# A change to a kernel

A Trainium2 kernel in raw Bass. Each change is traced through the code before it is run; then its result is given, and at the end why.

## The inputs

From the reference program:

~~~python
D_MODEL = 1024
BATCH = 1
SEQ = 512
DEPTH = 2
CONF_WIDTH = 512
CONF_KERNEL = 31
SC_WIDTH = 512
SC_KERNEL = 3
MLA_HEADS = 8
QK_NOPE = 64
QK_ROPE = 32
V_HEAD = 64
Q_LORA = 384
KV_LORA = 256
MLA_WIDTH = MLA_HEADS * V_HEAD
ROPE_THETA = 10000.0
Q_BLOCK = 128
N_BRANCH = 3
LN_EPS = 1e-5
RMS_EPS = 1e-6
DEEPNORM_ALPHA = (2 * DEPTH) ** 0.25
DEEPNORM_BETA = (8 * DEPTH) ** -0.25
ADA_SCALE = 0.5
IN_SIZES = (2 * CONF_WIDTH, CONF_WIDTH, 3 * SC_WIDTH, SC_WIDTH, Q_LORA, KV_LORA, QK_ROPE, MLA_WIDTH, N_BRANCH * D_MODEL)
D_IN = 2 * CONF_WIDTH + CONF_WIDTH + 3 * SC_WIDTH + SC_WIDTH + Q_LORA + KV_LORA + QK_ROPE + MLA_WIDTH + N_BRANCH * D_MODEL
CTX_LEN = 256
GRID_W = 64
N_MIXERS = 2
EXPAND = 2
D_INNER = EXPAND * D_MODEL
MLSTM_HEADS = 4
MLSTM_HEAD_DIM = D_INNER // MLSTM_HEADS
CHUNK = 64
CONV_K = 3
FOURIER_GROUPS = 8
FOURIER_GROUP_DIM = D_INNER // FOURIER_GROUPS
N_MLSTM_LAYERS = (DEPTH + 1) // 2
N_FOURIER_LAYERS = DEPTH // 2
EPS = 1e-6
H = MLSTM_HEADS
def setup_inputs(seed=0):
    out = dict(first_inputs(seed))
    for name, value in second_inputs(seed + 1).items():
        if name != "x":
            out[name + "_2"] = value
    return out
def setup_inputs(seed=0):
    import zlib
    import numpy as np
    out = dict(_drawn_inputs(seed))
    spreads = {}
    factors = {'b_ada': 8.0,
     'conv_a_w': 2.808,
     'conv_a_b': 8.0,
     'ln_a_g': 8.0,
     'ln_a_b': 8.0,
     'q_norm_g': 8.0,
     'kv_norm_g': 8.0,
     'w_uq': 8.0,
     'w_ukv': 4.372,
     'w_c_out': 4.558,
     'm_conv_b_2': 3.446,
     'm_b_i_2': 8.0}
    for name, (base, spread) in spreads.items():
        noise = np.random.default_rng([zlib.crc32(name.encode()), seed]).standard_normal(out[name].shape)
        drawn = base * np.exp(spread * noise) if base else spread * noise
        out[name] = __import__('jax').numpy.asarray(drawn.astype(out[name].dtype))
    for name, factor in factors.items():
        out[name] = (out[name] * factor).astype(out[name].dtype)
    return out
~~~

## The kernel

This version passes the check below. Parts that the changes do not touch are left out, as marked.

~~~python
from contextlib import ExitStack
import numpy as np
import concourse.bass as bass
from concourse import mybir
F32 = mybir.dt.float32
F32R = mybir.dt.float32r
I32 = mybir.dt.int32
ACT = mybir.ActivationFunctionType
ALU = mybir.AluOpType
AX = mybir.AxisListType.X
D = 1024
KT = D // 128
S = 512
# ... lines 14 to 32 left out
FD = E2 // FG
HP = S // 2 + 2
EPS = 1e-6
BLK = 1024
RING = 3
Q_BANK = (0, 1, 4, 5)
KV_BANK = (3, 6)
U_TMP = (0, 1, 3)
ADA_PARTS = 3 * D // S
# ... lines 42 to 65 left out
NVEC = _at
class Count:
    def __init__(self, known):
        self.n, self.at, self.known = 0, {}, known
# ... lines 70 to 75 left out
    def also(self, *label):
        assert label not in self.at, label
        self.at[label] = self.n
    def when(self, *label):
        return self.known[label] if self.known is not None else 1
def program(nc, io, known):
    ctx = ExitStack()
    with ctx:
        base = (nc.sbuf_base + 63) // 64 * 64
        names = [0]
        def at(offset, shape, dtype=F32):
            names[0] += 1
            return nc.alloc_sbuf_tensor_at(f"t{names[0]}_{offset}", list(shape), dtype, offset=base + offset)
        def sem(name):
            return ctx.enter_context(nc.semaphore(name))
        KB = 1024
        R_H, R_U, R_W = 0, 16 * KB, 48 * KB
        R_ADA, R_L, R_B = 84 * KB, 92 * KB, 122 * KB
        R_T, R_Q, R_V, R_C = 138 * KB, 148 * KB, 180 * KB, 196 * KB
        T = 2 * KB
        x = at(R_H, [128, KT, S])
        uH, uL = at(R_U, [128, KT, S], F32R), at(R_U + 16 * KB, [128, KT, S], F32R)
        w_raw = [at(R_W + 4 * KB * i, [128, BLK]) for i in range(RING)]
        w_hi = [at(R_W + 4 * KB * (RING + i), [128, BLK], F32R) for i in range(RING)]
        w_lo = [at(R_W + 4 * KB * (2 * RING + i), [128, BLK], F32R) for i in range(RING)]
        ada_raw = [at(R_ADA + T * i, [128, S]) for i in range(2)]
        ada_row = at(136 * KB, [128, S])
        ada_first = [at(o * KB, [128, 2, S]) for o in (*range(92, 133, 4), *range(148, 164, 4), 144, *range(164, 196, 4))]
        q_lat, kv_lat = at(R_L, [128, 3, S]), at(R_L + 3 * T, [128, 2, S])
        qnH, qnL = at(R_L + 5 * T, [128, 3, S], F32R), at(R_L + 8 * T, [128, 3, S], F32R)
        knH, knL = at(R_L + 11 * T, [128, 2, S], F32R), at(R_L + 13 * T, [128, 2, S], F32R)
        PA = TAPS_A - 1
        a_pad, a_acc = at(R_L, [128, NA, PA + S]), at(R_L + 5 * T, [128, NA, S])
        aH, aL = at(R_L + 9 * T, [128, NA, S], F32R), at(R_L, [128, NA, S], F32R)
# ... lines 110 to 112 left out
        tmp = [at(R_T + T * i, [128, S]) for i in range(5)]
# ... lines 114 to 121 left out
        rope = at(R_C, [128, S])
        ident, mask, ones = (at(R_C + T + 512 * i, [128, 128]) for i in range(3))
        vec = at(R_C + 2 * T, [128, NVEC])
# ... lines 125 to 127 left out
        c_act = at(o_small + 128, [128, KT, 4])
        c_t = at(o_small + 256, [128, KT, 4])
        ada = at(o_small + 384, [128, 5, 3 * KT])
        o_small += 384 + 480 + 32
        eps_ln, eps_rms = at(o_small, [128, 1]), at(o_small + 32, [128, 1])
        scale1 = at(o_small + 64, [128, 2, KT])
# ... lines 134 to 136 left out
        ada_acc = [[at(o + T * k, [128, S]) for k in range(2)] for o in (R_ADA + 2 * T, o_small)]
        o_small += 2 * T
        assert base + o_small <= nc.sbuf_usable_end, o_small
        banks = [ctx.enter_context(nc.psum_tensor(f"bank{i}", [128, 512], F32)) for i in range(8)]
        x_park = nc.dram_tensor("x_park", [KT, 128, S], F32, kind="Internal").ap()
        pe_done, act_done, dve_done = sem("pe_done"), sem("act_done"), sem("dve_done")
# ... lines 143 to 151 stand in the diff
        ctx_x = at(100 * KB, [128, KT, CTX])
        ctx_tmp = [at((108 + i) * KB, [128, CTX]) for i in range(5)]
        kH, kL = at(124 * KB, [128, NC, SEQ], F32R), at(136 * KB, [128, NC, SEQ], F32R)
# ... lines 155 to 200 left out
        ctx_landed, dft_landed, mask_landed = sem("ctx_landed"), sem("dft_landed"), sem("mask_landed")
        xm_parked, xc_parked = ([sem(f"{n}_parked{i}") for i in range(2)] for n in ("xm", "xc"))
        s_parked, xc_low = sem("s_parked"), sem("xc_low")
        xm_back, xc_back, s_back = sem("xm_back"), sem("xc_back"), sem("s_back")
# ... lines 205 to 221 left out
        cp, ca, cd = (Count(known and known[i]) for i in range(3))
        p, a, d = cp.mark, ca.mark, cd.mark
        P, A, Dn = cp.when, ca.when, cd.when
        def V(name, l=0, j=0, n=1):
            return vec[:, VEC[name, l] + j:VEC[name, l] + j + n]
# ... lines 227 to 240 left out
        ADA_PAIR = [[(1, 0, 1), (3, 1, 4)], [(2, 1, 2), (2, 2, 3)]]
        ADA_STEPS = sorted([*range(12), *range(0, 12, 3)])
        def ada_block(l, g, n):
# ... lines 244 to 260 stand in the diff
            def load_two_groups(i, l, ahead=2):
                for j in range(24):
                    load_block(i * 24 + (PER_LAYER * l + j), j % RING)
                    for n in range(16):
                        k = ada_block(l, j // 12, n)
                        if ADA_STEPS[n] == j % 12 and (l == 0 or n % 2) and (ahead or k < 96 + 14):
                            sp.wait_ge(ada_sums, i * 32 + (96 * l + 16 * (j // 12) + n + 1))
                            sp.dma_start(ada_raw[k % 2][:], io["w_ada"][i * (32 if l == 0 else 16) + (48 + k + 2)])\
                                .then_inc(ada_landed[k % 2], 16)
            for l in range(L1):
                groups = ADA_PARTS // 2 - (l == L1 - 1)
                with sp.Fori(0, groups) as i:
# ... lines 273 to 276 left out
                with sp.Fori(24, last // RING) as i:
# ... lines 278 to 280 left out
        def _(pool):
            def low_part(b, slot):
                pool.wait_ge(weights_hi, b + 1)
                pool.tensor_tensor(w_lo[slot][:], w_raw[slot][:], w_hi[slot][:].bitcast(F32),
# ... lines 285 to 300 left out
        def _(act):
            split = [0]
            def split_to(n):
                while split[0] < min(n, NBLOCKS):
                    b = split[0]
                    act.wait_ge(raw_landed[b % RING], 16 * (b // RING + 1))
                    if b >= RING:
                        act.wait_ge(pe_done, P("block", b - RING))
# ... lines 309 to 335 stand in the diff
                    .then_inc(act_done, a(l, "y", j))
            def u_high(l, j):
                act.wait_ge(dve_done, Dn(l, "u", j))
                if l and j == 0:
                    act.wait_ge(pe_done, P("block", B_Y(l - 1) + 35))
                act.activation(uH[:, j, :], tmp[U_TMP[j % 3]][:], ACT.Copy).then_inc(act_done, a(l, "uH", j))
            def norm_squares(tiles, js, cols, label, tmp=tmp, ready=None):
                for j in js:
                    if ready:
                        act.wait_ge(*ready(j))
                    if j >= 2:
                        act.wait_ge(pe_done, P(*label, "sq", j - 2))
                    act.activation(tmp[j % 2][:, 0:cols], tiles[:, j, :], ACT.Square).then_inc(act_done, a(*label, "sq", j))
# ... lines 349 to 352 left out
            def norm_high(hi, j, cols, shift, label, tmp=tmp):
                act.wait_ge(dve_done, Dn(*label, "scaled", j))
                act.activation(hi[:, j, :], tmp[3 + j % 2][:, 0:cols], ACT.Identity, bias=shift).then_inc(act_done, a(*label, "uH", j))
            for l in range(L1):
                for j in range(KT):
                    if l:
                        layer_out(l - 1, j)
# ... lines 360 to 366 stand in the diff
                    for j in range(KT):
                        act.dma_start(x_park[j], x[:, j, :]).then_inc(x_parked, 16)
                def evac(dst, bank, label, step, func=ACT.Copy, **kw):
# ... lines 370 to 388 left out
                for j in range(3):
                    act.wait_ge(dve_done, Dn(l, "qn", j))
                    act.activation(qnH[:, j, :], q_lat[:, j, :], ACT.Copy).then_inc(act_done, a(l, "qnH", j))
# ... lines 392 to 395 left out
                for h in range(HEADS):
                    evac(qf[0:NOPE, h, :], banks[Q_BANK[h % 4]][0:NOPE, :], (l, "q", h), None)
                    if h == 2:
                        for j in range(2):
                            act.wait_ge(dve_done, Dn(l, "kn", j))
                            act.activation(knH[:, j, :], kv_lat[:, j, :], ACT.Copy).then_inc(act_done, a(l, "knH", j))
# ... lines 402 to 421 left out
                def probs_unit():
# ... lines 423 to 428 left out
                    act.activation(prob_t[:, u % 2, 0:n], banks[5][:, 0:n], ACT.Copy).then_inc(act_done, a(l, "probs_t", u))
                    unit[0] += 1
                def o_turn(i):
# ... lines 432 to 434 left out
                    act.activation(o_t[:, :, i * 128:(i + 1) * 128], banks[5][:].rearrange("p (c q) -> p c q", c=NA),
                                   ACT.Copy).then_inc(act_done, a(l, "o_t", i))
# ... lines 437 to 462 left out
                for j in range(NA):
                    for k, name in enumerate(("xb", "gc", "gb", "bg")):
                        def mid(j=j, k=k, name=name):
                            act.wait_ge(pe_done, P(l, name, j))
                            if name == "xb":
                                if j:
                                    act.wait_ge(dve_done, Dn(l, "bc", j - 1))
                                act.activation(tmp[2][:], banks[k % 2][:], ACT.Copy).then_inc(act_done, a(l, "xb", j))
# ... lines 471 to 479 left out
                    act.activation(bH[:, j, :], tmp[1][:], ACT.Copy).then_inc(act_done, a(l, "bH", j))
# ... lines 481 to 490 left out
                for j in range(NA):
# ... lines 492 to 503 left out
                    act.activation(cH[:, j, :], tmp[1][:], ACT.Copy, scale=0.5).then_inc(act_done, a(l, "cH", j))
# ... lines 505 to 709 left out
            act.dma_start(mask_b[:], io["anticausal"]).then_inc(mask_landed, 16)
            for h in range(MH):
# ... lines 712 to 715 left out
                for k in range(2):
                    act.wait_ge(pe_done, P("g_row", h, k))
                    act.activation(g_row[:, k, CTX:], banks[4 + k][:], ACT.Copy).then_inc(act_done, a())
                    act.activation(g_row[:, k, 0:CTX], banks[2 + k][:, 0:CTX], ACT.Copy).then_inc(act_done, a("g_row", h, k))
# ... lines 720 to 731 left out
                def values(tiles):
                    for t in tiles:
# ... lines 734 to 736 left out
                        act.activation(vH[:, t, :], banks[V_BANK[t]][:], ACT.Copy).then_inc(act_done, a("vH", h, t))
# ... lines 738 to 746 left out
                def turned(i):
# ... lines 748 to 750 left out
                    act.activation(ptH[:, 0:CTX], banks[2][:, 0:CTX], ACT.Copy).then_inc(act_done, a())
                    act.activation(ptH[:, CTX:], banks[3][:], ACT.Copy).then_inc(act_done, a("ptH", h, i))
                def y_high(c):
# ... lines 754 to 756 left out
                    act.activation(yH[:, c, :], t2[2 + c % 2][:], ACT.Copy, scale=0.25).then_inc(act_done, a("yH", h, c))
# ... lines 758 to 785 left out
                else:
                    act.wait_ge(pe_done, P("h_t", h, NC - 1))
                    act.dma_start(d_raw[:], io["dft"]).then_inc(dft_landed, 16)
                for j in range(KT):
                    if h == MH - 1 and j == 4:
                        act.wait_ge(dft_landed, 16)
                        act.activation(dft1H[:].rearrange("p k c -> p (k c)"), d_raw[:, 0:512], ACT.Copy).then_inc(act_done, a())
                        act.activation(dft2H[:].rearrange("p k c -> p (k c)"), d_raw[:, 512:], ACT.Copy).then_inc(act_done, a("dftH"))
# ... lines 794 to 800 left out
            def fu_evac(g):
                for c in range(2):
# ... lines 803 to 805 left out
                    act.activation(f_uH[:, c, :], banks[c][:], ACT.Copy).then_inc(act_done, a("f_uH", g, c))
                    split_to(B_FU(g) + c + 1 + RING)
            def fy_evac(g):
                for t in range(4):
# ... lines 810 to 812 left out
                    act.activation(f_yH[:, t, :], banks[F_BANK[t % 3]][:, 0:256], ACT.Copy).then_inc(act_done, a("f_yH", g, t))
            def fz_evac(g):
# ... lines 815 to 817 left out
                act.activation(f_b[:], banks[5][:, 0:HP], ACT.Copy, scale=V("not_first")).then_inc(act_done, a("f_b", g))
# ... lines 819 to 824 left out
            def fy_high(g):
                for c in range(2):
                    act.wait_ge(dve_done, Dn("fy", g, c))
                    act.activation(fyH[:, 2 * g + c, :], f_s[c][:], ACT.Copy, scale=0.5).then_inc(act_done, a("fyH", g, c))
# ... lines 829 to 840 left out
            norm_squares(x, range(KT), S, ("nf",), (f_s[0], f_s[1], f_rstd), ready=lambda j: (dve_done, Dn("x3", j)))
            norm_std(S, KT, ("nf",), (f_s[0], f_s[1], f_rstd))
            for j in range(KT):
                act.wait_ge(dve_done, Dn("out", j))
                act.dma_start(io["out"][j], x[:, j, :]).then_inc(out_stored, 16)
            act.wait_ge(out_stored, 16 * KT)
        @block.vector
        def _(dve):
            def wd(*label):
                dve.wait_ge(dve_done, Dn(*label) if label else cd.n)
            def wa(*label):
                dve.wait_ge(act_done, A(*label))
            def wp(*label):
                dve.wait_ge(pe_done, P(*label))
            def low(dst, src, hi, *label):
                dve.tensor_tensor(dst, src, hi.bitcast(F32), ALU.subtract).then_inc(dve_done, d(*label))
            def twice_sigmoid_times(dst, tanh, by, *label):
                dve.scalar_tensor_tensor(dst, tanh, 1.0, by, ALU.add, ALU.mult).then_inc(dve_done, d(*label))
            def low_of(scale, dst, src, hi, *label):
                dve.scalar_tensor_tensor(dst, src, scale, hi.bitcast(F32), ALU.mult, ALU.subtract).then_inc(dve_done, d(*label))
            dve.memset(ones[:], 1.0).then_inc(dve_done, d())
            dve.memset(eps_ln[:], LN_EPS).then_inc(dve_done, d())
            dve.memset(eps_rms[:], RMS_EPS).then_inc(dve_done, d("consts"))
            wa("c_tanh")
# ... lines 865 to 876 stand in the diff
                    else:
                        wd()
                        dve.scalar_tensor_tensor(acc[:], src, c, acc[:], ALU.mult, ALU.add).then_inc(dve_done, d())
                cd.also("ada_first", part)
            def ada_out(row, bias, first, n, at=0):
                dve.tensor_tensor(ada[:, row, first:first + n], banks[7][:, at + first:at + first + n],
                                  V("b_ada", bias, first, n), ALU.add).then_inc(dve_done, d())
            made = [0]
            def products(block):
                l, at = divmod(block, PER_LAYER)
                while made[0] < 16 * ADA_PARTS * (l + 1):
                    g, n = divmod(made[0] - 16 * ADA_PARTS * l, 16)
                    if 12 * g + ADA_STEPS[n] > at:
                        break
                    k = ada_block(l, g, n)
                    which, tile = (n // 8, n % 8) if l == 0 else (n % 2, n // 2)
                    _, col, _ = ADA_PAIR[l][which]
# ... lines 894 to 900 stand in the diff
                        dve.scalar_tensor_tensor(acc[:], src[:], c, acc[:], ALU.mult, ALU.add).then_inc(ada_sums, 1)
                    made[0] += 1
            r_freq, r_phase, r_quarter, r_sign = (V("rope", 0, i)[64:128, :] for i in range(4))
            def scaled_vectors():
                for l in range(L1):
                    for name, n in (("conv_a_w", NA * TAPS_A), ("conv_b_w", NA * TAPS_B)):
                        dve.tensor_scalar(V(name, l, 0, n), V(name, l, 0, n), 0.5, None, ALU.mult).then_inc(dve_done, d())
                for name, n, by in (("m_conv_w", 16 * 9, 0.5), ("m_conv_b", 16, 0.5), ("m_skip", 16, 2.0)):
# ... lines 909 to 916 stand in the diff
                dve.tensor_scalar(turn, ang, 1.0 / (2.0 * np.pi), r_phase, ALU.mult, ALU.add).then_inc(dve_done, d())
                magic = 12582912.0
                for c in (magic, -magic):
                    wd()
                    dve.tensor_scalar(turn, turn, c, None, ALU.add).then_inc(dve_done, d())
                for c in TWO_PI_PARTS:
                    wd()
                    dve.scalar_tensor_tensor(ang, turn, -c, ang, ALU.mult, ALU.add).then_inc(dve_done, d())
                wd()
# ... lines 926 to 944 stand in the diff
                wd()
                dve.tensor_tensor(scale1[:, 1, :], scale1[:, 0, :], V("norm_g", 0, KT * g, KT), ALU.mult).then_inc(dve_done, d())
# ... lines 947 to 950 left out
            def norm_parts(tiles, hi, lo, js, cols, shift, label, tmp=tmp):
                def low_part(j):
                    wa(*label, "uH", j)
                    dve.scalar_tensor_tensor(lo[:, j, :], tmp[3 + j % 2][:, 0:cols], shift(j), hi[:, j, :].bitcast(F32),
                                             ALU.add, ALU.subtract).then_inc(dve_done, d(*label, "uL", j))
                for j in js:
                    if j >= 2:
                        wd(*label, "uL", j - 2)
                    dve.scalar_tensor_tensor(tmp[3 + j % 2][:, 0:cols], tiles[:, j, :], scale1[:, 1, j:j + 1], tmp[2][:, 0:cols],
                                             ALU.mult, ALU.mult).then_inc(dve_done, d(*label, "scaled", j))
                    if j > js[0]:
                        low_part(j - 1)
                low_part(js[-1])
# ... lines 964 to 975 stand in the diff
                        i = j - 1 if l else j
                        if i >= 3:
                            wd(l, "uL", i - 3)
                        if l:
# ... lines 980 to 988 stand in the diff
                    first_ada_part(4)
                    products(B_QL(l) + 2)
                    first_ada_part(5)
# ... lines 992 to 998 left out
                if l == 0:
                    dve.wait_ge(gate_taken, 2)
                    ada_out(0, 0, 2 * KT, KT)
                    cd.also("first_gate")
                for j in range(3):
                    wa(l, "qnH", j)
                    low(qnL[:, j, :], q_lat[:, j, :], qnH[:, j, :], l, "qnL", j)
                products(B_KR(l))
                def rotate(dst, bank, *label):
                    wd()
                    dve.tensor_tensor(tmp[3][64:96, :], bank[64:96, :], rope[64:96, :], ALU.mult).then_inc(dve_done, d())
                    dve.tensor_tensor(tmp[4][64:96, :], bank[96:128, :], rope[96:128, :], ALU.mult).then_inc(dve_done, d())
                    wd()
                    dve.tensor_tensor(dst, tmp[3][64:96, :], tmp[4][64:96, :], ALU.add).then_inc(dve_done, d(*label))
                wp(l, "k_rope")
                rotate(tmp[2][64:96, :], banks[1], l, "k_rope")
                products(B_UQ(l))
                for h in range(HEADS):
                    wp(l, "q", h)
# ... lines 1018 to 1039 left out
                def max_unit():
# ... lines 1041 to 1047 left out
                    dve.tensor_tensor(s[:, i * 128:(i + 1) * 128], s[:, i * 128:(i + 1) * 128], mask[:], ALU.add).then_inc(dve_done, d())
# ... lines 1049 to 1064 left out
                def conv_a(n):
                    while n and conv[0] < conv_ready[0] * TAPS_A:
                        j, k = conv[0] // TAPS_A, conv[0] % TAPS_A
                        src = a_pad[:, j, k:k + S]
                        if k == 0:
                            wd()
                            dve.tensor_scalar(a_acc[:, j, :], src, V("conv_a_w", l, j * TAPS_A), V("conv_a_b", l, j),
                                              ALU.mult, ALU.add).then_inc(dve_done, d(l, "tap", j, 0))
                        else:
                            wd(l, "tap", j, k - 1)
                            dve.scalar_tensor_tensor(a_acc[:, j, :], src, V("conv_a_w", l, j * TAPS_A + k), a_acc[:, j, :],
                                                     ALU.mult, ALU.add).then_inc(dve_done, d(l, "tap", j, k))
# ... lines 1077 to 1103 left out
                for j in range(NA):
                    units(8 + 4 * j, lambda: None)
                    def mid(j=j):
# ... lines 1107 to 1115 left out
                        for k in (1, 2):
                            wd()
                            dve.scalar_tensor_tensor(tmp[2][:], b_pad[:, k:k + S], w(k), tmp[2][:], ALU.mult, ALU.add).then_inc(dve_done, d())
# ... lines 1119 to 1157 left out
                wp(l, "a_mean")
                for j in range(NA):
                    dve.scalar_tensor_tensor(a_acc[:, j, :], banks[2][:], -1.0 / WA, a_acc[:, j, :], ALU.mult, ALU.add)\
# ... lines 1161 to 1176 left out
                for j in range(KT):
# ... lines 1178 to 1181 left out
                    if j % 2 == 0:
                        continue
                    for jj in (j - 1, j):
                        c = 3 * (jj % 2)
                        for k in range(3):
                            n = 3 * jj + k
                            wd()
                            wp(l, "yb", jj, k)
                            twice_sigmoid_times(sig[c + k][:], sig[c + k][:], banks[2 + n % 5][:], l, "gy", jj, k)
                        wd()
                        dve.tensor_tensor(sig[c][:], sig[c][:], sig[c + 1][:], ALU.add).then_inc(dve_done, d())
                        wd()
# ... lines 1194 to 1200 stand in the diff
                dve.wait_ge(x_back, 16 * KT * (l + 1))
                for j in range(KT):
                    wa(l, "wo", j)
                    dve.scalar_tensor_tensor(x[:, j, :], x_old[:, j, :], ALPHA, tmp[j % 2][:], ALU.mult, ALU.add)\
                        .then_inc(dve_done, d(l, "r", j))
                    if j:
                        wd()
                        dve.tensor_tensor(tmp[3][:], x[:, 0, :] if j == 1 else tmp[3][:], x[:, j, :], ALU.add).then_inc(dve_done, d(l, "r_sum", j))
                    if l == L1 - 1 and j == 6:
                        norm_scales(3, 0)
                        norm_recip(CTX, ("nc",), ctx_tmp)
                        norm_parts(ctx_x, cH2, cL2, range(KT), CTX, lambda i: ada[:, 3, i:i + 1], ("nc",), ctx_tmp)
                wp(l, "x_mean")
                for j in range(KT):
                    dve.scalar_tensor_tensor(x[:, j, :], banks[6][:], -1.0 / D, x[:, j, :], ALU.mult, ALU.add)\
# ... lines 1216 to 1224 left out
            norm_parts(x, uH, uL, range(KT), S, lambda j: ada[:, 2, j:j + 1], ("n0",))
# ... lines 1226 to 1229 left out
            def xm_parts(h, c):
                wa("xmH", h, c)
                low(xmL[:], xm_f[c % 2][:], xmH[:], "xmL", h, c)
            def conv(h, c, first=0, last=12):
                w = lambda k: V("m_conv_w", 0, 9 * (NC * h + c) + k)
                bias = V("m_conv_b", 0, NC * h + c)
                acc = c_acc[c % 2]
# ... lines 1237 to 1247 left out
                for out, src, k in order[first:last]:
                    if out is line and k == 3 or out is grid and k == 0:
                        dve.tensor_scalar(out, src, w(k), bias, ALU.mult, ALU.add).then_inc(dve_done, d())
                    else:
                        wd()
                        dve.scalar_tensor_tensor(out, src, w(k), out, ALU.mult, ALU.add).then_inc(dve_done, d())
# ... lines 1254 to 1305 left out
            for bank, lo, hi in ((banks[6], 0, CTX), (banks[7], CTX, SEQ)):
                wa("g_low", lo)
                dve.scalar_tensor_tensor(g_in[0:8, lo:hi], bank[0:8, 0:hi - lo], V("m_b_i")[0:8, :], g_in[0:8, lo:hi],
                                         ALU.add, ALU.add).then_inc(dve_done, d())
                dve.scalar_tensor_tensor(g_z[0:8, lo:hi], bank[32:40, 0:hi - lo], V("m_b_f")[32:40, :], g_z[32:40, lo:hi],
                                         ALU.add, ALU.add).then_inc(dve_done, d())
# ... lines 1312 to 1321 left out
            for k in range(2):
# ... lines 1323 to 1334 left out
                dve.tensor_tensor(g_m[k][0:8, :], g_F[k][0:8, :], g_M[k][0:8, :], ALU.add).then_inc(dve_done, d())
# ... lines 1336 to 1343 left out
            def diag(h, i):
# ... lines 1345 to 1347 left out
                for k, m in enumerate((mask, mask_b)):
                    dve.tensor_tensor(w_dir[:, k, d0:d0 + 128], g_row[:, k, d0:d0 + 128], m[:], ALU.add).then_inc(dve_done, d())
                cd.also("w_diag", h, i)
            def weigh(h, i):
# ... lines 1352 to 1355 left out
                for n, (k, lo, hi) in enumerate(((0, 0, d1), (1, 0, CTX), (1, d0, SEQ))):
                    dve.tensor_tensor_reduce(w_dir[:, k, lo:hi], w_dir[:, k, lo:hi], s_t[:, i, lo:hi], 1.0, 0.0,
                                             ALU.mult, ALU.add, den[:, n:n + 1]).then_inc(dve_done, d())
# ... lines 1359 to 1379 left out
            for h in range(MH):
# ... lines 1381 to 1409 left out
                def head_out(c):
# ... lines 1411 to 1416 left out
                    dve.tensor_tensor(t, t, y_b[:, c, :], ALU.add).then_inc(dve_done, d("y", h, c))
# ... lines 1418 to 1452 left out
                for j in range(KT):
# ... lines 1454 to 1458 left out
                    dve.scalar_tensor_tensor(x[:, j, :], banks[W_BANK[j % 4]][:], ada[:, 2, 2 * KT + j:2 * KT + j + 1], x[:, j, :],
                                             ALU.mult, ALU.add).then_inc(dve_done, d("x2", h, j))
# ... lines 1461 to 1472 left out
            def fz_parts(g):
# ... lines 1474 to 1477 left out
                dve.tensor_tensor(f_t[:, 1, 0:n], banks[4][:, 0:n], f_b[:, 0:n], ALU.add).then_inc(dve_done, d())
# ... lines 1479 to 1502 left out
            for j in range(KT):
                wp("f_out", j)
                dve.scalar_tensor_tensor(x[:, j, :], banks[j % 2][:], ada[:, 4, 2 * KT + j:2 * KT + j + 1], x[:, j, :],
                                         ALU.mult, ALU.add).then_inc(dve_done, d("x3", j))
# ... lines 1507 to 1513 left out
        def _(pe):
            def product(out, wh, wl, xh, xl, start, stop):
                pe.matmul(out, wh, xh, start=start, stop=False)
                pe.matmul(out, wh, xl, start=False, stop=False)
                return pe.matmul(out, wl, xh, start=False, stop=stop)
# ... lines 1519 to 1521 left out
            def chunk(out, tiles, label, ends=()):
                for n, (b, s, xh, xl) in enumerate(tiles):
                    if n == 0 or b != tiles[n - 1][0]:
                        pe.wait_ge(weights_lo, b + 1)
                    wh, wl = w_at(b, s)
                    mm = product(out, wh, wl, xh, xl, n == 0, n == len(tiles) - 1)
                    if b in ends and n + 1 < len(tiles) and tiles[n + 1][0] != b:
                        mm.then_inc(pe_done, p("block", b))
                mm.then_inc(pe_done, p(*label))
                if tiles[-1][0] in ends:
                    cp.also("block", tiles[-1][0])
                for b in ends:
# ... lines 1534 to 1541 stand in the diff
                            pe.wait_ge(weights_lo, b + n + 1)
                        wh, wl = w_at(b + n, k)
                        mm = product(bank[:], wh, wl, xh[:, k, :], xl[:, k, :], k == 0, k == KT - 1)
                        if k == KT - 1:
                            mm.then_inc(pe_done, p(*labels[n]))
                            cp.also("block", b + n)
            def ada_columns(part, sums, taken):
                for which, acc in enumerate(sums):
                    for j in range(4):
                        o = 24 * which + 4 * part + j
# ... lines 1552 to 1558 stand in the diff
                l, n = divmod(b, PER_LAYER)
                if l < L1 and n % 12 == 3 and 12 < n < 12 * ADA_PARTS + 12:
                    g = 6 * l + n // 12 - 1
                    pe.wait_ge(ada_sums, 16 * (g + 1))
                    if n == 15:
                        pe.wait_ge(dve_done, Dn("ada_out", 0) if l else Dn("first_gate"))
                    ada_columns(g % ADA_PARTS, ada_acc[g % 2], ada_taken)
            def sum_rows(bank, tile, n, j, label):
                pe.matmul(bank[:], ones[:], tile, start=(j == 0), stop=(j == n - 1)).then_inc(pe_done, p(*label))
            def context_tile(c):
                b = AB["x", 0, c]
                pe.wait_ge(dve_done, Dn("nc", "uL", KT - 1))
                pe.wait_ge(weights_lo, b + 1)
                for k in range(KT):
                    product(banks[2 + c][:, 0:CTX], *w_at(b, k), cH2[:, k, :], cL2[:, k, :], k == 0, k == KT - 1)
            def norm_sums(js, cols, label, tmp=tmp, bank=3):
                for j in js:
# ... lines 1576 to 1602 stand in the diff
                    gate_columns(4)
                for j in range(3):
                    pe.wait_ge(act_done, A(l, "q_lat_sq", j))
# ... lines 1606 to 1617 left out
                for h in range(HEADS):
# ... lines 1619 to 1624 left out
                    tiles = [(B_UQ(l) + (3 * h + k) // 8, (3 * h + k) % 8, qnH[:, k, :], qnL[:, k, :]) for k in range(3)]
                    ends = [B_UQ(l) + i for i in range(3) if 3 * h <= 8 * i + 7 < 3 * h + 3]
                    chunk(banks[Q_BANK[h % 4]][:], tiles, (l, "q", h), ends)
# ... lines 1628 to 1635 left out
                for t in range(4):
                    pe.wait_ge(act_done, A(l, "v", t - 2) if t >= 2 else A(l, "k", 6 + t))
                    for k in range(2):
                        vh, vl = (w[(b + k) % RING][:].rearrange("p (h c) -> p h c", h=HEADS)[:, :, NOPE:] for w in (w_hi, w_lo))
                        xh, xl = knH[:, k, t * 128:(t + 1) * 128], knL[:, k, t * 128:(t + 1) * 128]
# ... lines 1641 to 1764 left out
                for q in range(4):
# ... lines 1766 to 1769 left out
                    for c in range(2):
                        jj = 2 * q + c
                        for k in range(3):
# ... lines 1773 to 1781 left out
                            b, half = B_Y(l) + 9 * q + 6 + (3 * c + k) // 2, (3 * c + k) % 2
                            xh, xl = ((aH, aL), (bH, bL), (cH, cL))[k]
# ... lines 1784 to 1939 left out
            for h in range(MH):
# ... lines 1941 to 1951 left out
                def turn(i):
# ... lines 1953 to 2078 left out
def layer_blocks(g, l):
# ... lines 2080 to 2082 left out
    part = {n: w[:, off[i]:off[i + 1]] for i, n in enumerate(("a", "ag", "b", "bg", "q", "kv", "kr", "cg", "mg"))}
# ... lines 2084 to 2110 left out
def vectors_of(g):
# ... lines 2112 to 2134 left out
    rope = np.zeros((128, 4), np.float32)
    rope[64:, 0] = np.tile(inv, 4)
# ... lines 2137 to 2178 left out
def second_layout(g):
    c, k = np.arange(FD)[:, None], np.arange(128)[None, :]
    ang = 2 * np.pi * (c * k % FD) / FD
# ... lines 2182 to 2185 left out
    ang = 2 * np.pi * (n * q % S) / S
# ... lines 2187 to 2194 left out
def layout(inputs):
    g = {k: np.asarray(v) for k, v in inputs.items()}
    vectors = vectors_of(g)
    blocks = [b for l in range(L1) for b in layer_blocks(g, l)]
    blocks += second_blocks(g)
    ada = [w.reshape(KT, 128, ADA_PARTS, S).transpose(2, 0, 1, 3) for w in (*g["w_ada"], *g["w_ada_2"])]
    ada = np.concatenate([a.reshape(-1, 128, S) for a in (ada[0], np.stack([ada[1], ada[3]], axis=1), ada[2])])
# ... lines 2202 to 2214 left out
def kernel(**inputs):
# ... lines 2216 to 2218 left out
    def build(known):
        nc = bacc.Bacc("TRN2", target_bir_lowering=False, num_devices=1)
        io = {n: nc.dram_tensor(n, a.shape, mybir.dt.from_np(a.dtype), kind="ExternalInput").ap() for n, a in arrays.items()}
        io["out"] = nc.dram_tensor("out", (KT, 128, S), F32, kind="ExternalOutput").ap()
# ... lines 2223 to 2227 left out
~~~

## The check

Each version is built for the chip and then run in the instruction-level simulator with its race detector on. The run must end, and the outputs must be finite and agree with the reference within bounds. A version can fail by a data race, a semaphore race, a deadlock, NaN or inf, wrong values, a read of memory that it has not written, or a refusal by the build. The simulator fills memory that was never written with NaN and refuses most reads of bytes that still belong to an earlier tile.

## Change 1, to the kernel above

~~~diff
--- before.py
+++ after.py
@@ -143,9 +143,10 @@
         weights_hi, weights_lo = sem("weights_hi"), sem("weights_lo")
         raw_landed = [sem(f"raw_landed{i}") for i in range(RING)]
         ada_landed = [sem(f"ada_landed{i}") for i in range(2)]
-        ada_first_landed = [sem(f"ada_first_landed{i}") for i in range(ADA_PARTS)]
+        ada_first_landed = [sem(f"ada_first_landed{i}") for i in range(4 * ADA_PARTS)]
         ada_sums, ada_taken, gate_taken = sem("ada_sums"), sem("ada_taken"), sem("gate_taken")
-        c_landed, consts_landed, pos_landed, x_landed = (sem(f"{n}_landed") for n in ("c", "consts", "pos", "x"))
+        c_landed, vec_landed, consts_landed, pos_landed = (sem(f"{n}_landed") for n in ("c", "vec", "consts", "pos"))
+        x_landed = [sem(f"x_landed{i}") for i in range(2)]
         x_parked, x_back, out_stored = sem("x_parked"), sem("x_back"), sem("out_stored")
         cH2, cL2 = at(84 * KB, [128, KT, CTX], F32R), at(92 * KB, [128, KT, CTX], F32R)
         xcH, xcL = at(100 * KB, [128, NC, SEQ], F32R), at(112 * KB, [128, NC, SEQ], F32R)
@@ -244,17 +245,26 @@
             return g * 16 + n if l == 0 else 96 + g * 8 + n // 2
         @block.sync
         def _(sp):
+            def first_ada(k):
+                sp.dma_start(ada_first[k][:], io["w_ada"][2 * k:2 * k + 2].rearrange("t p c -> p t c")).then_inc(ada_first_landed[k], 16)
             sp.dma_start(c_in[:], io["c_cols"]).then_inc(c_landed, 16)
-            sp.dma_start(vec[:], io["vectors"]).then_inc(consts_landed, 16)
+            first_ada(1)
+            first_ada(3)
+            for r in range(RING):
+                sp.dma_start(w_raw[r][:], io["blocks"][r]).then_inc(raw_landed[r], 16)
+            sp.dma_start(vec[:], io["vectors"]).then_inc(vec_landed, 16)
+            first_ada(9)
+            first_ada(11)
+            for j in range(KT // 2, KT):
+                sp.dma_start(x[:, j, :], io["x"][j]).then_inc(x_landed[1], 16)
+            for k in (4, 12, 5, 13, 6, 14, 7, 15):
+                first_ada(k)
             sp.dma_start(ident[:], io["ident"]).then_inc(consts_landed, 16)
             sp.dma_start(mask[:], io["causal"]).then_inc(consts_landed, 16)
-            for k in range(1, 16, 2):
-                sp.dma_start(ada_first[k][:], io["w_ada"][2 * k:2 * k + 2].rearrange("t p c -> p t c"))\
-                    .then_inc(ada_first_landed[k // 4], 16)
-            for r in range(RING):
-                sp.dma_start(w_raw[r][:], io["blocks"][r]).then_inc(raw_landed[r], 16)
             for k in range(2):
                 sp.dma_start(ada_raw[k][:], io["w_ada"][48 + k]).then_inc(ada_landed[k], 16)
+            for k in range(16, 24):
+                first_ada(k)
             def load_block(b, slot):
                 sp.wait_ge(weights_lo, b + 1)
                 sp.dma_start(w_raw[slot][:], io["blocks"][b + RING]).then_inc(raw_landed[slot], 16)
@@ -309,27 +319,22 @@
                     act.activation(w_hi[b % RING][:], w_raw[b % RING][:], ACT.Copy).then_inc(weights_hi, 1)
                     split[0] += 1
             def first_ada(k):
-                act.dma_start(ada_first[k][:], io["w_ada"][2 * k:2 * k + 2].rearrange("t p c -> p t c")).then_inc(ada_first_landed[k // 4], 16)
-            for k in range(0, 16, 2):
+                act.dma_start(ada_first[k][:], io["w_ada"][2 * k:2 * k + 2].rearrange("t p c -> p t c")).then_inc(ada_first_landed[k], 16)
+            for k in (0, 2, 8, 10):
                 first_ada(k)
                 if k == 0:
-                    act.dma_start(tmp[0][:].bitcast(I32), io["positions"].partition_broadcast(128)).then_inc(pos_landed, 16)
+                    act.dma_start(tmp[2][:].bitcast(I32), io["positions"].partition_broadcast(128)).then_inc(pos_landed, 16)
                     act.wait_ge(c_landed, 16)
                     act.activation(c_t[:], c_in[:], ACT.Tanh, scale=0.5).then_inc(act_done, a("c_tanh"))
-            def row_out(part):
-                act.wait_ge(pe_done, P("ada_row", part))
-                if part > 1:
-                    act.wait_ge(pe_done, P("ada_columns", part - 2))
-                act.activation(ada_row[0:1, :], banks[6][0:1, :], ACT.Copy).then_inc(act_done, a("ada_row", part))
-            for j in range(KT):
-                act.dma_start(x[:, j, :], io["x"][j]).then_inc(x_landed, 16)
-            for k in range(16, 24):
-                first_ada(k)
-            act.wait_ge(dve_done, Dn("rope_angle"))
-            act.activation(rope[64:128, :], tmp[1][64:128, :], ACT.Sin).then_inc(act_done, a("rope_sin"))
-            row_out(1)
-            row_out(3)
+            def row_out(half):
+                act.wait_ge(pe_done, P("ada_row", half))
+                if half:
+                    act.wait_ge(pe_done, P("ada_columns", half - 1))
+                act.activation(ada_row[0:1, :], banks[6][0:1, :], ACT.Copy).then_inc(act_done, a("ada_row", half))
+            for j in range(KT // 2):
+                act.dma_start(x[:, j, :], io["x"][j]).then_inc(x_landed[0], 16)
             split_to(3)
+            row_out(0)
             def layer_out(l, j):
                 act.wait_ge(dve_done, Dn(l, "x_norm", j))
                 act.activation(x[:, j, :], x[:, j, :], ACT.Identity, bias=V("ln_b", l, j), scale=V("ln_g", l, j))\
@@ -360,7 +365,12 @@
                         if j:
                             u_high(l, j - 1)
                     else:
+                        if j == KT // 2:
+                            row_out(1)
                         u_high(l, j)
+                if l == 0:
+                    act.wait_ge(dve_done, Dn("rope_angle"))
+                    act.activation(rope[64:128, :], tmp[4][64:128, :], ACT.Sin).then_inc(act_done, a("rope_sin"))
                 if l:
                     u_high(l, KT - 1)
                     act.wait_ge(act_done, A(l - 1, "y", KT - 1))
@@ -865,12 +875,13 @@
             dve.tensor_scalar(c_t[:], c_t[:], 0.5, 0.5, ALU.mult, ALU.add).then_inc(dve_done, d())
             wd()
             dve.tensor_tensor(c_act[:], c_t[:], c_in[:], ALU.mult).then_inc(dve_done, d("c_act"))
-            def first_ada_part(part):
-                acc = ada_acc[part // 2][0] if part < 4 else tmp[4]
+            def first_ada_part(part, tiles=KT):
+                acc = ada_acc[part][0] if part < 2 else tmp[4]
                 if part == 5:
                     dve.wait_ge(gate_taken, 1)
-                dve.wait_ge(ada_first_landed[part], 64)
-                for k in range(KT):
+                for k in range(tiles):
+                    if k % 2 == 0:
+                        dve.wait_ge(ada_first_landed[4 * part + k // 2], 16)
                     src, c = ada_first[4 * part + k // 2][:, k % 2, :], c_act[:, k, 0:1]
                     if k == 0:
                         dve.tensor_scalar(acc[:], src, c, None, ALU.mult).then_inc(dve_done, d())
@@ -894,7 +905,8 @@
                     acc, src, c = ada_acc[g % 2][which], ada_raw[k % 2], c_act[:, tile, col:col + 1]
                     dve.wait_ge(ada_landed[k % 2], 16 * (k // 2 + 1))
                     if tile == 0:
-                        dve.wait_ge(ada_taken, 2 + max(6 * l + g - 1, 0))
+                        if 6 * l + g > 1:
+                            dve.wait_ge(ada_taken, 6 * l + g - 1)
                         dve.tensor_scalar(acc[:], src[:], c, None, ALU.mult).then_inc(ada_sums, 1)
                     else:
                         dve.wait_ge(ada_sums, made[0] - (l and 1))
@@ -909,8 +921,8 @@
                     dve.tensor_scalar(V(name, 0, 0, n), V(name, 0, 0, n), by, None, ALU.mult).then_inc(dve_done, d())
             def rope_angle():
                 dve.wait_ge(pos_landed, 16)
-                ang, turn = tmp[1][64:128, :], tmp[2][64:128, :]
-                dve.tensor_copy(ang, tmp[0][64:128, :].bitcast(I32)).then_inc(dve_done, d())
+                ang, turn = tmp[4][64:128, :], tmp[2][64:128, :]
+                dve.tensor_copy(ang, tmp[2][64:128, :].bitcast(I32)).then_inc(dve_done, d())
                 wd()
                 dve.tensor_scalar(ang, ang, r_freq, None, ALU.mult).then_inc(dve_done, d())
                 wd()
@@ -926,19 +938,20 @@
                 dve.tensor_scalar(ang, ang, r_quarter, None, ALU.add).then_inc(dve_done, d())
                 wd()
                 dve.tensor_scalar(ang, ang, 3.1415925, -3.1415925, ALU.min, ALU.max).then_inc(dve_done, d("rope_angle"))
+            def first_half(half):
+                wp("ada_columns", half)
+                for k in range(2):
+                    ada_out(0, 0, KT * k + 4 * half, 4)
+                cd.also("first_out", half)
+                wd()
+                dve.tensor_scalar(scale1[:, 0, 4 * half:4 * half + 4], ada[:, 0, KT + 4 * half:KT + 4 * half + 4], 1.0, None, ALU.add)\
+                    .then_inc(dve_done, d())
+                dve.wait_ge(x_landed[half], 16 * KT // 2)
+                wd()
             wd()
             first_ada_part(0)
-            dve.wait_ge(consts_landed, 48)
-            scaled_vectors()
-            rope_angle()
-            first_ada_part(2)
-            wa("rope_sin")
-            dve.tensor_scalar(rope[64:128, :], rope[64:128, :], r_sign, None, ALU.mult).then_inc(dve_done, d("rope"))
-            wp("ada_columns", 3)
-            dve.wait_ge(ada_taken, 2)
-            wd()
-            ada_out(0, 0, 0, 2 * KT)
-            cd.also("first_out")
+            dve.wait_ge(vec_landed, 16)
+            first_half(0)
             def norm_scales(row, g):
                 wd()
                 dve.tensor_scalar(scale1[:, 0, :], ada[:, row, KT:2 * KT], 1.0, None, ALU.add).then_inc(dve_done, d())
@@ -964,12 +977,18 @@
             def x_norm(l, j):
                 dve.tensor_tensor(x[:, j, :], x[:, j, :], tmp[2][:], ALU.mult).then_inc(dve_done, d(l, "x_norm", j))
             for l in range(L1):
-                if l == 0:
-                    dve.wait_ge(x_landed, 16 * KT)
-                wd()
-                dve.tensor_scalar(scale1[:, 0, :], ada[:, l, KT:2 * KT], 1.0, None, ALU.add).then_inc(dve_done, d())
-                wd()
+                if l:
+                    wd()
+                    dve.tensor_scalar(scale1[:, 0, :], ada[:, l, KT:2 * KT], 1.0, None, ALU.add).then_inc(dve_done, d())
+                    wd()
                 for j in range(KT + 2):
+                    if l == 0 and j == KT // 2:
+                        for i in (j - 2, j - 1):
+                            wa(l, "uH", i)
+                            low(uL[:, i, :], tmp[U_TMP[i % 3]][:], uH[:, i, :], l, "uL", i)
+                        first_ada_part(1)
+                        first_ada_part(3, KT // 2)
+                        first_half(1)
                     if l and j < KT:
                         x_norm(l - 1, j)
                     if l and 0 < j <= KT or l == 0 and j < KT:
@@ -980,9 +999,16 @@
                             wa(l - 1, "y", i)
                         dve.tensor_scalar(tmp[U_TMP[i % 3]][:], x[:, i, :], scale1[:, 0, i:i + 1], ada[:, l, i:i + 1],
                                           ALU.mult, ALU.add).then_inc(dve_done, d(l, "u", i))
-                    if j >= 2:
+                    if j >= 2 and (l or j - 2 not in (KT // 2 - 2, KT // 2 - 1)):
                         wa(l, "uH", j - 2)
                         low(uL[:, j - 2, :], tmp[U_TMP[(j - 2) % 3]][:], uH[:, j - 2, :], l, "uL", j - 2)
+                if l == 0:
+                    wd()
+                    rope_angle()
+                    dve.wait_ge(consts_landed, 32)
+                    scaled_vectors()
+                    wa("rope_sin")
+                    dve.tensor_scalar(rope[64:128, :], rope[64:128, :], r_sign, None, ALU.mult).then_inc(dve_done, d("rope"))
                 products(B_QL(l) + 1)
                 if l == 0:
                     wd()
@@ -1194,7 +1220,7 @@
                         dve.tensor_tensor(sig[c][:], sig[c][:], sig[c + 2][:], ALU.add).then_inc(dve_done, d(l, "m", jj))
                         wa(l, "mH", jj)
                         low_of(0.5, mL[:, jj, :], sig[c][:], mH[:, jj, :], l, "mL", jj)
-                dve.wait_ge(ada_taken, 2 + ADA_PARTS * (l + 1))
+                dve.wait_ge(ada_taken, ADA_PARTS * (l + 1))
                 for which, (bias, _, row) in enumerate(ADA_PAIR[l]):
                     ada_out(row, bias, 0, 3 * KT, 3 * KT * which)
                 cd.also("ada_out", l)
@@ -1534,8 +1560,10 @@
                     pair_columns(b)
             def u_chunk(bank, b, label):
                 chunk(bank[:], [(b, k, uH[:, k, :], uL[:, k, :]) for k in range(KT)], label, (b,))
-            def first_chunks(out, b, labels, ready, xh=uH, xl=uL):
+            def first_chunks(out, b, labels, ready, xh=uH, xl=uL, middle=None):
                 for k in range(KT):
+                    if k == KT // 2 and middle:
+                        middle()
                     pe.wait_ge(dve_done, ready(k))
                     for n, bank in enumerate(out):
                         if k == 0:
@@ -1552,7 +1580,7 @@
                         mm = pe.matmul(banks[7][:, o:o + 1], acc[:, 128 * j:128 * (j + 1)], ones[:, 0:1], start=True, stop=True)
                 mm.then_inc(taken, 1)
             def gate_columns(part):
-                pe.wait_ge(dve_done, Dn("first_out"))
+                pe.wait_ge(dve_done, Dn("first_out", 1))
                 pe.wait_ge(dve_done, Dn("ada_first", part))
                 ada_columns(part, [tmp[4]], gate_taken)
             def pair_columns(b):
@@ -1576,27 +1604,34 @@
                     pe.wait_ge(act_done, A(*label, "sq", j))
                     pe.matmul(banks[bank][:, 0:cols], ones[:], tmp[j % 2][:, 0:cols], start=(j == 0), stop=(j == KT - 1))\
                         .then_inc(pe_done, p(*label, "sq", j))
-            pe.wait_ge(dve_done, Dn("c_act"))
-            for part in range(4):
-                if part % 2 == 0:
+            def first_scale(half):
+                part, k0 = 2 + half, half * KT // 2
+                if half:
+                    pe.wait_ge(act_done, A("ada_row", 0))
+                for k in range(k0, KT):
+                    if k % 2 == 0:
+                        pe.wait_ge(ada_first_landed[4 * part + k // 2], 16)
+                    mm = pe.matmul(banks[6][0:1, :], c_act[:, k, 0:1], ada_first[4 * part + k // 2][:, k % 2, :],
+                                   start=(k == k0), stop=(k == KT - 1))
+                mm.then_inc(pe_done, p("ada_row", half))
+                pe.wait_ge(dve_done, Dn("ada_first", half))
+                for j in range(4):
+                    o = 4 * half + j
+                    pe.matmul(banks[7][:, o:o + 1], ada_acc[half][0][:, 128 * j:128 * (j + 1)], ones[:, 0:1], start=True, stop=True)
+                if half:
                     pe.wait_ge(dve_done, Dn("ada_first", part))
-                    ada_columns(part, ada_acc[part // 2][:1], ada_taken)
-                    continue
-                pe.wait_ge(ada_first_landed[part], 64)
-                if part > 1:
-                    pe.wait_ge(act_done, A("ada_row", part - 2))
-                for k in range(KT):
-                    mm = pe.matmul(banks[6][0:1, :], c_act[:, k, 0:1], ada_first[4 * part + k // 2][:, k % 2, :],
-                                   start=(k == 0), stop=(k == KT - 1))
-                mm.then_inc(pe_done, p("ada_row", part))
-                pe.wait_ge(act_done, A("ada_row", part))
+                pe.wait_ge(act_done, A("ada_row", half))
                 for j in range(4):
                     o = 4 * part + j
-                    mm = pe.matmul(banks[7][:, o:o + 1], ada_row[0:1, 128 * j:128 * (j + 1)], ones[0:1, 0:1], start=True, stop=True)
-                mm.then_inc(pe_done, p("ada_columns", part))
+                    if half:
+                        pe.matmul(banks[7][:, o:o + 1], tmp[4][:, 128 * j:128 * (j + 1)], ones[:, 0:1], start=True, stop=False)
+                    mm = pe.matmul(banks[7][:, o:o + 1], ada_row[0:1, 128 * j:128 * (j + 1)], ones[0:1, 0:1], start=not half, stop=True)
+                mm.then_inc(pe_done, p("ada_columns", half))
+            pe.wait_ge(dve_done, Dn("c_act"))
+            first_scale(0)
             for l in range(L1):
                 first_chunks([banks[0], banks[1], banks[4]], B_QL(l), [(l, "q_lat", j) for j in range(3)],
-                             lambda k: Dn(l, "uL", k))
+                             lambda k: Dn(l, "uL", k), middle=(lambda: first_scale(1)) if l == 0 else None)
                 pe.wait_ge(act_done, A(l, "q_lat", 1))
                 u_chunk(banks[1], B_KVL(l), (l, "kv_lat", 0))
                 if l == 0:
~~~

### Trace

1. Inventory, in diff order.
- Semaphores: `ada_first_landed` grows from 6 to 24, `vec_landed` is new, and `x_landed` becomes two.
- SP queue: odd `ada_first` tiles, the raw blocks, vec, x tiles 4..7 and `ada_first` 4-7 and 12-15 in a new order, then ident, mask, `ada_raw` and tiles 16..23.
- ACT head: loads 0, 2, 8, 10, positions into `tmp[2]`, x tiles 0..3, then `split_to(3)` and `row_out(0)`.
- ACT layer 0: `row_out(1)` before `u_high(0, 4)`, and the Sin after the loop, reading `tmp[4]`.
- DVE `first_ada_part`: part 3 goes into `tmp[4]`, with a wait per pair of tiles.
- DVE `products`: the `ada_taken` thresholds drop by 2.
- DVE `rope_angle`: works in `tmp[4]` and `tmp[2]`.
- DVE `first_half`: new, filling `ada` and `scale1` by halves.
- DVE u loop: has a middle at j == 4, with rope and scaling after the loop.
- PE: `first_chunks` gets `middle`, `gate_columns` waits for `first_out` 1, and `first_scale` uses banks 6 and 7.

2. Semaphore counts. Each `ada_first_landed[k]` gets one DMA of 16 and is waited at 16. ACT issues k = 0, 2, 8, 10; SP issues 1, 3, 9, 11, 4, 12, 5, 13, 6, 14, 7, 15 and 16..23. Together that is all 24. `x_landed[0]` gets 4 × 16 = 64 and `x_landed[1]` 64; the wait is 16·8//2 = 64. `consts_landed` gets 32 from ident and mask and is waited at 32. `vec_landed` is waited at 16 before `ada_out` reads `b_ada`. These close at full counts.

3. `ada_taken`. Before, parts 0 and 2 incremented it twice. Now only `pair_columns` does. The pair for g > 1 needs g-1 counts, and the layer end needs 6(l+1). For pairs 0 and 1, `ada_acc[0]` and `ada_acc[1]` were last read by `first_scale(0)` and `first_scale(1)`. DVE passed `wp("ada_columns", 0)` and `wp("ada_columns", 1)` before `products` runs. Closed.

4. Could the middle deadlock? PE at k == 4 has already consumed uL 3. DVE at j == 4 makes uL 2 and uL 3 from uH 2 and uH 3, which ACT produces before `row_out(1)`. PE `first_scale(1)` needs `ada_row` 0 (ACT, early), landed[14] and landed[15] (SP, no waits in front), DVE `ada_first` 1 and 3, and `ada_row` 1. ACT `row_out(1)` needs PE `ada_row` 1 and `ada_columns` 0. DVE `first_half(1)` needs `ada_columns` 1. The chain is acyclic.

5. Banks 6 and 7. PE's second write of bank 7 comes after `Dn("ada_first", 1)`, which follows DVE's `first_half(0)` reads of bank 7. Bank 6 is rewritten after `A("ada_row", 0)`. In half 1 each column's pair of matmuls (start True, then False) is consecutive, so a later clear of the bank's bits cannot hurt an earlier finished column; the Trainium skill's PSUM page says only the bits are cleared, not the data. The column sum is also complete: `tmp[4]` holds tiles 0..3 of part 3 and the row holds tiles 4..7.

6. Addresses of the early loads, since the u loop now starts before part 3 is read. `ada_first` offsets: `range(92, 133, 4)` gives 92, 96, ..., 132, eleven entries, k = 0..10. `range(148, 164, 4)` gives 148, 152, 156, 160 for k = 11..14. Then 144 for k = 15, then 164..192 for k = 16..23. Each tile is 2·512·4 = 4096 bytes. So `ada_first[15]` occupies 144..148 KB. `tmp` starts at `R_T` = 138 KB with 2 KB steps: `tmp[0]` 138, `tmp[1]` 140, `tmp[2]` 142, `tmp[3]` 144, `tmp[4]` 146. `ada_first[15]` is therefore exactly `tmp[3]` plus `tmp[4]`. The first hunk starts at line 143 on both sides, so neither allocation is altered.

7. Who writes `tmp[3]` early? `U_TMP = (0, 1, 3)`. In the layer 0 loop, j = 0 writes `tmp[0]`, j = 1 writes `tmp[1]` and j = 2 writes `tmp[3]`, by `dve.tensor_scalar(tmp[U_TMP[i % 3]][:], ...)`. DVE has by then waited for `ada_first_landed[0..3]`, `vec_landed`, `ada_columns` 0 and `x_landed[0]`. Through PE, `ada_columns` 0 also implies landed[8..11]. Does any of these imply landed[15]? The DMA of k = 15 is the last of SP's group, after the upper x tiles, with its own semaphore. The Trainium skill's DMA page says completion is not FIFO per issuing engine. In any case DVE waits on nothing issued by SP after it. So the DMA write of 144..148 KB and the DVE write of 144..146 KB are unordered, as is ACT's read of `tmp[3]` in `u_high(0, 2)`.

8. Does a wait order the other side, the consumer of tile 15? PE reads `ada_first[15][:, k % 2, :]` for k = 6, 7 in `first_scale(1)`, which runs after `ready(3)`, that is, after u 2 has been written. If the DMA lands first, u 2 overwrites tile 6 of part 3. If it lands last, it may overwrite u 2 before ACT and DVE read it. Neither order is correct.

9. The second half has the same fault. `first_ada_part(3, KT // 2)` writes `acc = tmp[4]`, 146..148 KB, which is row `k % 2 == 1` of `ada_first[15]`. It waits on landed[12] and landed[13] only, and on no `ada_row` 1 from PE. PE's matmul for k = 7 reads those bytes with nothing between. Formerly the first u write came after `wp("ada_columns", 3)`, which followed PE's read; that wait left with the removed block.

10. Remaining places. Positions land in `tmp[2]`, 142..144 KB, clear of tile 15. The int32 copy to `tmp[4]` in `rope_angle` follows `ada_columns` 1, so PE has finished with it. `first_ada_part(4)` rewrites `tmp[4]` after `wa("rope_sin")`. The `ada_row` buffer at 136 KB lies between tile 10 (132..136) and `tmp[0]`, so it is clear.

11. Weighing. The overlap of `ada_first[15]` with `tmp[3]` and `tmp[4]` is fixed by printed offsets, and the missing order holds on every schedule. A race detector should meet it at the layer 0 u write for j = 2, or at the load of tile 15, before any output is compared. Wrong values would be the consequence, but the unordered access comes first. The forecast is a data race.

Verdict before the run: it fails with a data race (chance of passing: 4 in 100).

### Result

The version read memory that it had not written, or went out of bounds.

~~~text
RuntimeError: Attempt to read data for sbuf tensor t31_147456_79 (id: 36) accessed memory that's potentially conflicting with
  - t63_149504_111 (line 88, 
~~~

## Trying a fix

Steps 6 and 9 found it: `t31_147456_79` is `ada_first[15]` at 144 KB, and `t63_149504_111` is `tmp[4]` at 146 KB; the message is cut after it. Tile 15 needs bytes outside `tmp` that stay idle until PE has read it, which also mends `tmp[3]`.

~~~diff
--- before.py
+++ after.py
@@ -101,5 +101,5 @@
         ada_raw = [at(R_ADA + T * i, [128, S]) for i in range(2)]
         ada_row = at(136 * KB, [128, S])
-        ada_first = [at(o * KB, [128, 2, S]) for o in (*range(92, 133, 4), *range(148, 164, 4), 144, *range(164, 196, 4))]
+        ada_first = [at(o * KB, [128, 2, S]) for o in (*range(92, 133, 4), *range(148, 164, 4), 44, *range(164, 196, 4))]
         q_lat, kv_lat = at(R_L, [128, 3, S]), at(R_L + 3 * T, [128, 2, S])
         qnH, qnL = at(R_L + 5 * T, [128, 3, S], F32R), at(R_L + 8 * T, [128, 3, S], F32R)
~~~

Tile 15 now fills 44 to 48 KB, the bytes of `uL[:, 6:8, :]`. PE waits for its load and reads it before `ada_columns` 1; DVE waits for that count in `first_half(1)`, before it makes u 4 to 7 and so uL 6 and 7. No space is added and no count moves. The risk is a left-out early user of that range, or another fault of the reordered start that this one hid; neither shows in the printed lines. Chance of passing: 86 in 100.

The patched version passed the check.

The run confirms that moving tile 15 to 44 KB, with no added wait, clears the refusal and that the check found no other fault in the version; it was not run on a chip. It cures the fault: the tile's bytes lie outside `tmp`, and `first_half(1)` already orders their reuse. Every reordering of the change stays. Code left out could still name that range early; the pass, not the printed lines, speaks for it.

## Why change 1 failed

The deciding rule comes from the check: most reads through one tensor are refused when another has taken their bytes. That the k = 7 matmul raised it is likely, since its operand is row 1 of tile 15; the message names the tensors, not the instruction.

In the original kernel `wp("ada_columns", 3)` kept DVE out of `tmp[3]` and `tmp[4]` until PE had read tile 15.

On a chip nothing in the code orders DVE's writes of `tmp[4]` after the load of tile 15 or after PE's k = 7 read. If DVE writes before PE's k = 7 read, weight tile 7 is lost, and if the load lands after DVE's writes, the partial sum is lost. For row 1 only the order load, PE read, DVE write is harmless. It was not run there.

The trace in hindsight. Steps 6 and 9 reached the real pair. Step 11 chose the wrong kind: "the unordered access comes first". It assumed that the race detector speaks before the memory check. The printed check already says the simulator "refuses most reads of bytes that still belong to an earlier tile", and two tensor names over 146..148 KB, with PE reading through the displaced one, fit that.

Step 11 also led with the u write to `tmp[3]`; the printed part of the message names `tmp[4]`.

Step 8's "Neither order is correct" is too strong for row 0. A load landing after DVE's `low` of u 2 would leave both uses intact, since u 5 follows the middle. Row 1 also has a good order, in which the load lands and PE reads k = 7 before DVE writes `tmp[4]`, but no wait enforces it.

Step 9's "landed[12] and landed[13] only" is true of that call; `landed[4..7]`, passed in part 1, order nothing about tile 15 either. The patched version has neither overlap.

To carry over. When a change lets scratch tensors be written earlier, list the tensors placed by hand at the same offsets and find the wait that puts their last read first. Where two names overlap and the displaced one is read, rank the checker's refusal of that read beside a race.
